# A change to a kernel

A Trainium2 kernel in Tile for eight cores. Each change is traced through the code before it is run; then its result is given, and at the end why.

## The reference

~~~python
import jax, jax.numpy as jnp
from jax import lax
import numpy as np
D_MODEL = 1024
BATCH = 1
SEQ = 1024
DEPTH = 1
HEAD_DIM = 64
N_ATTN_HEADS = 8
N_KV_HEADS = 2
GQA_GROUP = N_ATTN_HEADS // N_KV_HEADS
ATTN_WIDTH = N_ATTN_HEADS * HEAD_DIM
KV_WIDTH = N_KV_HEADS * HEAD_DIM
N_RWKV_HEADS = 8
RWKV_WIDTH = N_RWKV_HEADS * HEAD_DIM
MIX_WIDTH = ATTN_WIDTH + RWKV_WIDTH
WINDOW = 128
BLOCK = 128
DECAY_LORA = 64
ICLR_LORA = 64
GATE_LORA = 128
RWKV_SHIFT_WIDTH = 3 * RWKV_WIDTH + DECAY_LORA + ICLR_LORA + GATE_LORA
IN_WIDTH = ATTN_WIDTH + 2 * KV_WIDTH + RWKV_SHIFT_WIDTH
D_FF = 4 * D_MODEL
RMS_EPS = 1e-6
GN_EPS = 64e-5
L2_EPS = 1e-12
NEG_INF = -1e30
kernel_name = 'hybrid_swa_sink_alibi_rwkv7_block'
def rms_norm(x, g):
    xf = x.astype(jnp.float32)
    y = xf * lax.rsqrt(jnp.mean(xf * xf, axis=-1, keepdims=True) + RMS_EPS)
    return (y * g.astype(jnp.float32)).astype(x.dtype)
def alibi_slopes():
    h = jnp.arange(1, N_ATTN_HEADS + 1, dtype=jnp.float32)
    return jnp.exp2(-8.0 * h / N_ATTN_HEADS)
def sliding_window_attention(q, k, v, sinks):
    B, T = q.shape[0], q.shape[1]
    nb = T // BLOCK
    qb = q.reshape(B, nb, BLOCK, N_KV_HEADS, GQA_GROUP, HEAD_DIM)
    def band(t):
        tp = jnp.pad(t, ((0, 0), (BLOCK, 0), (0, 0), (0, 0)))
        tp = tp.reshape(B, nb + 1, BLOCK, N_KV_HEADS, HEAD_DIM)
        return jnp.concatenate([tp[:, :-1], tp[:, 1:]], axis=2)
    kb, vb = band(k), band(v)
    s = jnp.einsum('bnqkgd,bnskd->bnkgqs', qb, kb).astype(jnp.float32) * (HEAD_DIM ** -0.5)
    qi = jnp.arange(BLOCK)[:, None]
    kj = jnp.arange(2 * BLOCK)[None, :]
    dist = qi - kj + BLOCK
    bias = -alibi_slopes().reshape(N_KV_HEADS, GQA_GROUP, 1, 1) * dist.astype(jnp.float32)
    key_pos = jnp.arange(nb)[:, None] * BLOCK + jnp.arange(2 * BLOCK)[None, :] - BLOCK
    valid = ((dist >= 0) & (dist < WINDOW))[None] & (key_pos >= 0)[:, None, :]
    s = jnp.where(valid[None, :, None, None], s + bias, NEG_INF)
    sink = sinks.astype(jnp.float32).reshape(1, 1, N_KV_HEADS, GQA_GROUP, 1, 1)
    m = jnp.maximum(jnp.max(s, axis=-1, keepdims=True), sink)
    e = jnp.exp(s - m)
    p = e / (jnp.sum(e, axis=-1, keepdims=True) + jnp.exp(sink - m))
    o = jnp.einsum('bnkgqs,bnskd->bnqkgd', p.astype(vb.dtype), vb)
    return o.reshape(B, T, ATTN_WIDTH)
def rwkv7_recurrence(r, w, k, v, a, b):
    B, _, H, N = r.shape
    def step(S, inp):
        rt, wt, kt, vt, at, bt = inp
        sa = jnp.einsum('bhij,bhj->bhi', S, at)
        S = S * wt[:, :, None, :] + sa[..., None] * bt[:, :, None, :] + vt[..., None] * kt[:, :, None, :]
        return S, jnp.einsum('bhij,bhj->bhi', S, rt)
    xs = tuple(jnp.moveaxis(t, 1, 0) for t in (r, w, k, v, a, b))
    S0 = jnp.zeros((B, H, N, N), jnp.float32)
    _, y = lax.scan(step, S0, xs)
    return jnp.moveaxis(y, 0, 1)
def rwkv7_time_mix(xr, xk, xv, xw, xa, xg, w0, w2, a0, a2, g2, k_k, k_a, r_k, ln_w, ln_b):
    out_dtype = xr.dtype
    f = lambda t: t.astype(jnp.float32)
    xr, xk, xv, xw, xa, xg = f(xr), f(xk), f(xv), f(xw), f(xa), f(xg)
    B, T, _ = xr.shape
    heads = lambda t: t.reshape(B, T, N_RWKV_HEADS, HEAD_DIM)
    w_log = -jax.nn.softplus(-(f(w0) + jnp.tanh(xw) @ f(w2))) - 0.5
    decay = jnp.exp(-jnp.exp(w_log))
    a = jax.nn.sigmoid(f(a0) + xa @ f(a2))
    g = jax.nn.sigmoid(xg) @ f(g2)
    kk = heads(xk * f(k_k))
    kk = kk / jnp.maximum(jnp.sqrt(jnp.sum(kk * kk, axis=-1, keepdims=True)), L2_EPS)
    k = xk * (1.0 + (a - 1.0) * f(k_a))
    r_h, k_h, v_h, a_h = heads(xr), heads(k), heads(xv), heads(a)
    y = rwkv7_recurrence(r_h, heads(decay), k_h, v_h, -kk, kk * a_h)
    mu = jnp.mean(y, axis=-1, keepdims=True)
    var = jnp.mean(jnp.square(y - mu), axis=-1, keepdims=True)
    y = ((y - mu) * lax.rsqrt(var + GN_EPS)).reshape(B, T, RWKV_WIDTH) * f(ln_w) + f(ln_b)
    bonus = jnp.sum(r_h * k_h * f(r_k).reshape(N_RWKV_HEADS, HEAD_DIM), axis=-1, keepdims=True) * v_h
    y = (y + bonus.reshape(B, T, RWKV_WIDTH)) * g
    return y.astype(out_dtype)
def setup_float32(seed: int = 0) -> dict:
    key = jax.random.key(0)
    ks = jax.random.split(key, 20)
    f32 = jnp.float32
    L = DEPTH
    def nrm(k, shape, scale):
        return jax.random.normal(k, shape, f32) * scale
    return {
        'x': nrm(ks[0], (BATCH, SEQ, D_MODEL), 1.0),
        'attn_norm_g': 1.0 + nrm(ks[1], (L, D_MODEL), 0.02),
        'w_in': nrm(ks[2], (L, D_MODEL, IN_WIDTH), D_MODEL ** -0.5),
        'attn_sinks': nrm(ks[3], (L, N_ATTN_HEADS), 1.0),
        'rwkv_mu': jax.random.uniform(ks[4], (L, RWKV_SHIFT_WIDTH), f32),
        'w0': jax.random.uniform(ks[5], (L, RWKV_WIDTH), f32, -4.0, 0.0),
        'w2': nrm(ks[6], (L, DECAY_LORA, RWKV_WIDTH), 0.5 * DECAY_LORA ** -0.5),
        'a0': nrm(ks[7], (L, RWKV_WIDTH), 0.1),
        'a2': nrm(ks[8], (L, ICLR_LORA, RWKV_WIDTH), ICLR_LORA ** -0.5),
        'g2': nrm(ks[9], (L, GATE_LORA, RWKV_WIDTH), GATE_LORA ** -0.5),
        'k_k': 0.85 + nrm(ks[10], (L, RWKV_WIDTH), 0.02),
        'k_a': 1.0 + nrm(ks[11], (L, RWKV_WIDTH), 0.02),
        'r_k': nrm(ks[12], (L, RWKV_WIDTH), 0.1),
        'ln_x_w': 1.0 + nrm(ks[13], (L, RWKV_WIDTH), 0.02),
        'ln_x_b': nrm(ks[14], (L, RWKV_WIDTH), 0.02),
        'w_out': nrm(ks[15], (L, MIX_WIDTH, D_MODEL), MIX_WIDTH ** -0.5),
        'mlp_norm_g': 1.0 + nrm(ks[16], (L, D_MODEL), 0.02),
        'w_up': nrm(ks[17], (L, D_MODEL, D_FF), D_MODEL ** -0.5),
        'w_down': nrm(ks[18], (L, D_FF, D_MODEL), D_FF ** -0.5),
        'final_norm_g': 1.0 + nrm(ks[19], (D_MODEL,), 0.02),
    }
def reference_float32(x, attn_norm_g, w_in, attn_sinks, rwkv_mu, w0, w2, a0, a2, g2, k_k, k_a, r_k,
              ln_x_w, ln_x_b, w_out, mlp_norm_g, w_up, w_down, final_norm_g):
    B, T, _ = x.shape
    c1 = ATTN_WIDTH
    c2 = c1 + KV_WIDTH
    c3 = c2 + KV_WIDTH
    r1 = RWKV_WIDTH
    r2 = 2 * RWKV_WIDTH
    r3 = 3 * RWKV_WIDTH
    r4 = r3 + DECAY_LORA
    r5 = r4 + ICLR_LORA
    for l in range(DEPTH):
        h = rms_norm(x, attn_norm_g[l])
        z = h @ w_in[l]
        q = z[..., :c1].reshape(B, T, N_ATTN_HEADS, HEAD_DIM)
        ka = z[..., c1:c2].reshape(B, T, N_KV_HEADS, HEAD_DIM)
        va = z[..., c2:c3].reshape(B, T, N_KV_HEADS, HEAD_DIM)
        attn_out = sliding_window_attention(q, ka, va, attn_sinks[l])
        zr = z[..., c3:]
        zr_prev = jnp.pad(zr, ((0, 0), (1, 0), (0, 0)))[:, :-1]
        zs = zr + (zr_prev - zr) * rwkv_mu[l]
        rwkv_out = rwkv7_time_mix(zs[..., :r1], zs[..., r1:r2], zs[..., r2:r3],
                                  zs[..., r3:r4], zs[..., r4:r5], zs[..., r5:],
                                  w0[l], w2[l], a0[l], a2[l], g2[l], k_k[l], k_a[l], r_k[l],
                                  ln_x_w[l], ln_x_b[l])
        x = x + jnp.concatenate([attn_out, rwkv_out], axis=-1) @ w_out[l]
        h = rms_norm(x, mlp_norm_g[l])
        x = x + jnp.square(jax.nn.relu(h @ w_up[l])) @ w_down[l]
    return rms_norm(x, final_norm_g)
_drawn_inputs = setup_float32
def setup_float32(seed=0):
    import zlib
    import numpy as np
    out = dict(_drawn_inputs(seed))
    spreads = {}
    factors = {'attn_norm_g': 3.44,
     'w2': 3.881,
     'a0': 3.799,
     'k_k': 200.0,
     'k_a': 6.749,
     'ln_x_w': 196.383,
     'ln_x_b': 200.0,
     'mlp_norm_g': 15.977,
     'final_norm_g': 23.154,
     'attn_sinks': 64.0}
    for name, (base, spread) in spreads.items():
        noise = np.random.default_rng([zlib.crc32(name.encode()), seed]).standard_normal(out[name].shape)
        drawn = base * np.exp(spread * noise) if base else spread * noise
        out[name] = __import__('jax').numpy.asarray(drawn.astype(out[name].dtype))
    for name, factor in factors.items():
        out[name] = (out[name] * factor).astype(out[name].dtype)
    return out
def setup_inputs():
    return {k: jnp.asarray(v).astype(jnp.bfloat16) for k, v in setup_float32(0).items()}
def reference(**inputs):
    out = reference_float32(**{k: v.astype(jnp.float32) for k, v in inputs.items()})
    return jax.tree.map(lambda v: v.astype(jnp.bfloat16), out)
~~~

## The kernel

This version passes the check below. Parts that the changes do not touch are left out, as marked.

~~~python
import numpy as np
import ml_dtypes
from concourse import mybir
import concourse.bass as bass
from concourse.libnrt import PhysicalAddress
from concourse.replica_groups import get_dma_mask_from_physical, logical_to_physical_core_id
A = mybir.ActivationFunctionType
O = mybir.AluOpType
X = mybir.AxisListType.X
BF = mybir.dt.bfloat16
F32 = mybir.dt.float32
F16 = mybir.dt.float16
U16 = mybir.dt.uint16
I32 = mybir.dt.int32
GROUPS = [list(range(8))]
CE = -float(np.exp(-0.5))
def input_shard_spec():
    return {}
def _consts():
    bf = ml_dtypes.bfloat16
    i = np.arange(128)
    s, t = i[:, None], i[None, :]
    ident = (s == t)
    strict_u = (s < t)
    incl_u = (s <= t)
    strict_l = (t < s)
    m16 = (s // 16 == t // 16)
    up = []
    for w in (32, 64, 128):
        up.append((s // w == t // w) & (s // (w // 2) != t // (w // 2)) & strict_u)
    bones = np.zeros((128, 2))
    bones[:64, 0] = 1
    bones[64:, 1] = 1
    cent = ident.astype(np.float64) - (s // 64 == t // 64) / 64.0
    idp = (s % 64 == np.arange(64)[None, :])
    b8 = np.zeros((128, 4, 8))
    for p in range(4):
        for hp in range(2):
            b8[64 * hp:64 * hp + 64, p, 2 * p + hp] = 1
    cb = np.concatenate([m16 & strict_l, m16 & strict_u] + up + [idp, bones, cent], axis=1).astype(np.float32).astype(bf)
    ca = np.concatenate([b8.reshape(128, 32).astype(np.float32).astype(bf).view(np.uint16)], axis=1)
    cu = np.concatenate([strict_u, incl_u], axis=1).astype(np.uint16)
    c = np.arange(129)[None, :]
    tri = ((s < c).astype(np.float32) - (s < 64).astype(np.float32)).astype(np.float16)
    qi = np.arange(128)[:, None]
    kj = np.arange(256)[None, :]
    dist = qi - kj + 128
    bias = np.zeros((2, 128, 8, 256), np.float32)
    for e in range(2):
        ok = (dist >= 0) & (dist < 128)
        if e == 0:
            ok = ok & (kj >= 128)
        for h in range(8):
            bias[e, :, [0, 2, 1, 3, 4, 6, 5, 7].index(h), :] = np.where(ok, -(2.0 ** -(h + 1)) * dist, -1e30)
    flag = np.zeros((8, 128, 10), np.float32)
    for c in range(8):
        flag[c, :, c] = 1
        flag[c, :, 8] = c > 0
    cb = np.concatenate([cb.view(np.uint16), cu, incl_u.astype(np.float32).astype(bf).view(np.uint16), (s == (t + 64) % 128).astype(np.float32).astype(bf).view(np.uint16)], axis=1).view(bf)
    ca = np.concatenate([ca, tri.view(np.uint16), np.zeros((128, 1), np.uint16)], axis=1).view(bf)
    return cb, ca, ident.astype(np.float32).astype(bf), flag, bias.astype(bf).reshape(2, 128, 2048)
def kernel(tc, ins, outs):
    nc = tc.nc
    V, S, G, PE, SY = nc.vector, nc.scalar, nc.gpsimd, nc.tensor, nc.sync
    out = outs[0][0]
    cb_np, ca_np, id_np, flag_np, bias_np = _consts()
    ca_d = nc.inline_tensor(ca_np, name="ca_d")
    cb_d = nc.inline_tensor(cb_np, name="cb_d")
    id_d = nc.inline_tensor(id_np, name="id_d")
    flag_d = nc.inline_tensor(flag_np, name="flag_d")
    bias_d = nc.inline_tensor(bias_np, name="bias_d")
    from contextlib import ExitStack
    es = ExitStack()
    with es:
        wp = es.enter_context(tc.sbuf_pool(name="wp", bufs=1))
        cp = es.enter_context(tc.sbuf_pool(name="cp", bufs=1))
        pp = es.enter_context(tc.sbuf_pool(name="pp", bufs=1))
        early_cm = tc.sbuf_pool(name="early", bufs=1)
        sp = early_cm.__enter__()
# ... lines 80 to 82 left out
        def bank(shape, dtype=F32):
            return ps.tile(shape, dtype, name="bk", tag="bk", bufs=4)
        def fbank(shape, dtype=F32):
            return ps.tile(shape, dtype, name="fl", tag="fl", bufs=4)
        def tt(o, a, b, op=O.mult, eng=None):
            (eng or V).tensor_tensor(o, a, b, op=op)
        pid_sp = SY.partition_id()
        x = ins["x"][0]
        xo = cp.tile([128, 1024], BF, name="xo")
        xh = cp.tile([128, 1024], BF, name="xh")
        pos = (pid_sp + 7) // 8
        flag = cp.tile([128, 10], F32, name="flag")
        SY.dma_start(out=xo[:], in_=x[bass.ds(pid_sp * 128, 128), :])
        SY.dma_start(out=xh[:], in_=x[bass.ds(((pid_sp + 7) % 8) * 128, 128), :])
        ident = cp.tile([128, 128], BF, name="ident")
        S.dma_start(out=ident[:], in_=id_d[:, :])
        ident = ident[:]
        prm = cp.tile([32, 128], BF, name="prm")
        prm2 = cp.tile([32, 128], BF, name="prm2")
        rows = lambda ap: ap.rearrange("o (r c) -> (o r) c", c=128)
        S.dma_start(out=prm[0:8, :], in_=rows(ins["attn_norm_g"][:, :]))
        S.dma_start(out=prm[8:22, :], in_=rows(ins["rwkv_mu"][:, :]))
        S.dma_start(out=prm[22:26, :], in_=rows(ins["k_k"][:, :]))
        epst = cp.tile([128, 2], F32, name="epst")
        V.memset(epst[:, 0:1], 1e-6)
        V.memset(epst[:, 1:2], 64e-5)
        mhalf = cp.tile([128, 8], F32, name="mhalf")
        V.memset(mhalf[:], -0.5)
        wl = cp.tile([128, 2, 512], BF, name="wl")
        V.memset(wl[:], 0.0)
        one = cp.tile([1, 128], BF, name="one")
        V.memset(one[:], 1.0)
        w0r = cp.tile([1, 512], BF, name="w0r")
        G.dma_start(out=prm2[8:12, :], in_=rows(ins["k_a"][:, :]))
        G.dma_start(out=prm2[0:8, :], in_=rows(ins["mlp_norm_g"][:, :]))
        G.dma_start(out=prm2[12:16, :], in_=rows(ins["r_k"][:, :]))
        G.dma_start(out=prm2[16:20, :], in_=rows(ins["a0"][:, :]))
        G.dma_start(out=wl[0:64, 0, :], in_=ins["w2"][0])
        G.dma_start(out=wl[64:128, 1, :], in_=ins["a2"][0])
        ca = cp.tile([128, ca_np.shape[1]], BF, name="ca")
        T1r = sp.tile([128, 8, 128], BF, name="T1r")
        T2a = sp.tile([128, 8, 128], BF, name="T2a")
        T2r = sp.tile([128, 8, 128], BF, name="T2r")
        V.memset(T2a[:], 0.0)
        cb = cp.tile([128, cb_np.shape[1]], BF, name="cb")
# ... lines 128 to 137 left out
        wat = sp.tile([128, 8, 768], BF, name="wat")
        wbig = wpool.tile([128, 8, 1792], BF, name="win")
        wi = ins["w_in"][0].rearrange("(k p) c -> p k c", p=128)
        def load_win(c0, c1):
            t, o = (wat, 0) if c0 < 768 else (wbig, 768)
            SY.dma_start(out=t[:, :, c0 - o:c1 - o], in_=wi[:, :, c0:c1])
        load_win(2304, 2560)
        SY.dma_start(out=flag[:], in_=flag_d[bass.ds(pid_sp, 1), :, :].rearrange("o p f -> (o p) f"))
        for j in (2, 3):
            load_win(768 + 256 * j, 1024 + 256 * j)
        SY.dma_start(out=ca[:], in_=ca_d[:, :])
        for j in (0, 1):
            load_win(768 + 256 * j, 1024 + 256 * j)
        SY.dma_start(out=cb[:], in_=cb_d[:, :])
        for j in (4, 5):
            load_win(768 + 256 * j, 1024 + 256 * j)
        for j in (2, 0, 1):
            load_win(256 * j, 256 * j + 256)
        bias = cp.tile([128, 2048], BF, name="bias")
        SY.dma_start(out=bias[:], in_=bias_d[bass.ds(pos, 1), :, :].rearrange("o p f -> (o p) f"))
        g2 = cp.tile([128, 512], BF, name="g2")
        SY.dma_start(out=g2[:], in_=ins["g2"][0])
        sink = cp.tile([128, 8], BF, name="sink")
        SY.dma_start(out=sink[:], in_=ins["attn_sinks"][0:1, :].partition_broadcast(128))
        lnw = cp.tile([128, 512], BF, name="lnw")
        SY.dma_start(out=lnw[:], in_=ins["ln_x_w"][0:1, :].partition_broadcast(128))
        lnb = cp.tile([128, 512], BF, name="lnb")
        SY.dma_start(out=lnb[:], in_=ins["ln_x_b"][0:1, :].partition_broadcast(128))
        fng = cp.tile([128, 1024], BF, name="fng")
        SY.dma_start(out=fng[:], in_=ins["final_norm_g"].rearrange("(o d) -> o d", o=1).partition_broadcast(128))
        wo = wp.tile([128, 8, 1024], BF, name="wo")
        wov = ins["w_out"][0]
        for j in range(2):
            SY.dma_start(out=wo[:, 4 * j:4 * j + 4, :], in_=wov[512 * j:512 * j + 512, :].rearrange("(k p) f -> p k f", p=128))
        wu = wp.tile([128, 8, 4096], BF, name="wu")
        wuv = ins["w_up"][0].rearrange("(k p) f -> p k f", p=128)
        def load_wu(j):
            return SY.dma_start(out=wu[:, :, 512 * j:512 * j + 512], in_=wuv[:, :, 512 * j:512 * j + 512])
        for j in range(3):
            load_wu(j)
        dum = cp.tile([128, 4], F32, name="dum")
        S.activation(dum[:, 0:1], epst[:, 0:1], A.Tanh)
        ss1 = cp.tile([128, 4], F32, name="ss1")
        sst = cp.tile([128, 2], F32, name="sst")
        r1 = cp.tile([128, 2], F32, name="r1")
        jk = wpool.tile([128, 1024], BF, name="jk")
        jk2 = wpool.tile([128, 1024], BF, name="jk2")
        for j, xs in enumerate((xo, xh)):
            S.activation(jk[:, 512 * j:512 * j + 512], xs[:, 0:512], A.Square, scale=1.0 / 32, accum_out=ss1[:, 2 * j:2 * j + 1])
            V.scalar_tensor_tensor(jk2[:, 512 * j:512 * j + 512], xs[:, 512:1024], 1.0 / 1024, xs[:, 512:1024], op0=O.mult, op1=O.mult, accum_out=ss1[:, 2 * j + 1:2 * j + 2])
            V.scalar_tensor_tensor(sst[:, j:j + 1], ss1[:, 2 * j:2 * j + 1], 1e-6, ss1[:, 2 * j + 1:2 * j + 2], op0=O.add, op1=O.add)
        tt(r1[:], sst[:], mhalf[:, 0:2], op=O.pow, eng=G)
        rh = cp.tile([128, 1], F32, name="rh")
        tt(rh[:], r1[:, 1:2], flag[:, 8:9])
        hT = sp.tile([128, 8, 256], BF, name="hT")
        def norm_T(src, rcol, c0, nm):
            xn = wpool.tile([128, 1024], BF, name=nm)
            for hf in range(2):
                V.tensor_scalar(xn[:, 512 * hf:512 * hf + 512], src[:, 512 * hf:512 * hf + 512], rcol, None, op0=O.mult)
                b = bank([128, 4, 128], BF)
                for k in range(4):
                    PE.transpose(b[:, k, :], xn[:, 512 * hf + 128 * k:512 * hf + 128 * k + 128], ident)
                if hf == 0:
                    tt(hT[:, 0:4, c0:c0 + 128], b[:], pT[:, 0:4].unsqueeze(2).to_broadcast([128, 4, 128]))
                else:
                    for k in range(4):
                        S.activation(hT[:, 4 + k, c0:c0 + 128], b[:, k, :], A.Copy, scale=pT[:, 4 + k:5 + k])
        pT = cp.tile([128, 46], F32, name="pT")
        pb = bank([128, 64], BF)
        PE.transpose(pb[:, 0:26], prm[0:26, :], ident[0:26, 0:26])
        V.tensor_copy(pT[:, 0:8], pb[:, 0:8])
        V.tensor_copy(pT[:, 16:34], pb[:, 8:26])
        wb = bank([128, 128])
        for _ in range(30):
            PE.matmul(wb[:], ident, ident, start=True, stop=True, skip_group_check=True)
        norm_T(xo, r1[:, 0:1], 128, "xno")
        norm_T(xh, rh[:], 0, "xnh")
        pb = bank([128, 64], BF)
        PE.transpose(pb[:, 0:20], prm2[0:20, :], ident[0:20, 0:20])
        V.tensor_copy(pT[:, 8:16], pb[:, 0:8])
        V.tensor_copy(pT[:, 34:46], pb[:, 8:20])
        G.dma_start(out=w0r[:], in_=ins["w0"][:, :])
        omm = cp.tile([128, 16], F32, name="omm")
        V.tensor_scalar(omm[:, 0:14], pT[:, 16:30], -1.0, 1.0, op0=O.mult, op1=O.add)
        kng = cp.tile([128, 4], F32, name="kng")
        V.tensor_scalar(kng[:], pT[:, 30:34], -1.0, None, op0=O.mult)
        a0h = cp.tile([128, 4], F32, name="a0h")
        V.tensor_scalar(a0h[:], pT[:, 42:46], 0.5, None, op0=O.mult)
        kc1 = cp.tile([128, 4], F32, name="kc1")
        V.tensor_scalar(kc1[:], pT[:, 34:38], 0.5, None, op0=O.mult)
        kc0 = cp.tile([128, 4], F32, name="kc0")
        V.tensor_scalar(kc0[:], pT[:, 34:38], -0.5, 1.0, op0=O.mult, op1=O.add)
        def proj_shift(c0, M, dst, mucol, bank=bank):
            b = bank([128, 129])
            for k in range(8):
                PE.matmul(b[0:M, :], wbig[:, k, c0 - 768:c0 - 768 + M], hT[:, k, 127:256], start=(k == 0), stop=(k == 7))
            u = wpool.tile([128, 128], F32, name="ush", tag="ush", bufs=4)
            S.activation(u[0:M, :], b[0:M, 1:129], A.Copy, scale=omm[0:M, mucol:mucol + 1])
            V.scalar_tensor_tensor(dst, b[0:M, 0:128], pT[0:M, 16 + mucol:17 + mucol], u[0:M, :], op0=O.mult, op1=O.add)
        xl = sp.tile([128, 128], BF, name="xl")
        xg = sp.tile([128, 128], BF, name="xg")
# ... lines 239 to 241 left out
        zk = wpool.tile([128, 4, 128], BF, name="zk")
        zr = sp.tile([128, 4, 128], BF, name="zr")
        zv = sp.tile([128, 4, 128], BF, name="zv")
        for p in range(4):
            proj_shift(768 + 512 + 128 * p, 128, zk[:, p, :], 4 + p)
        bw = bank([128, 512])
        PE.matmul(bw[:], xl[:], wl[:, 0, :], start=True, stop=False)
        PE.matmul(bw[:], one[:], w0r[:], start=False, stop=True)
        th = wpool.tile([128, 512], F32, name="th")
        S.activation(th[:], bw[:], A.Tanh, scale=0.5)
        sg = wpool.tile([128, 512], F16, name="sg")
        V.tensor_scalar(sg[:], th[:], 0.5, 0.5, op0=O.mult, op1=O.add)
        kr = wpool.tile([128, 4, 128], BF, name="kr")
        sq = wpool.tile([128, 4, 128], BF, name="sq")
        for p in range(4):
            V.tensor_scalar(kr[:, p, :], zk[:, p, :], kng[:, p:p + 1], None, op0=O.mult)
        for p in range(4):
            S.activation(sq[:, p, :], zk[:, p, :], A.Square, scale=kng[:, p:p + 1])
# ... lines 260 to 262 left out
        nv = sp.tile([128, 8], F32, name="nv")
        V.tensor_scalar(nv[:], bs[:], 1e-24, None, op0=O.max)
        nr = sp.tile([128, 8], F32, name="nr")
        nt = sp.tile([128, 8], F32, name="nt")
        V.tensor_scalar(nr[:].bitcast(I32), nv[:].bitcast(I32), -0.5, 1597463007.0, op0=O.mult, op1=O.add)
        nrb = sp.tile([128, 8], BF, name="nrb")
# ... lines 269 to 275 left out
        tha = wpool.tile([128, 4, 128], BF, name="tha")
        for p in range(4):
            S.activation(tha[:, p, :], ba[:, p, :], A.Tanh, scale=0.5, bias=a0h[:, p:p + 1])
        avn = wpool.tile([128, 4, 128], BF, name="avn")
        V.tensor_scalar(avn[:], tha[:], -0.5, -0.5, op0=O.mult, op1=O.add)
        E = wpool.tile([128, 4, 129], BF, name="E")
        En = wpool.tile([128, 4, 129], BF, name="En")
        Ef = sp.tile([128, 4], F32, name="Ef")
        Em = sp.tile([128, 4], F32, name="Em")
        for hf in range(2):
# ... lines 286 to 294 left out
        nrx = sp.tile([128, 8, 64], BF, name="nrx")
# ... lines 296 to 298 left out
        RA = sp.tile([128, 4, 2, 128], BF, name="RA")
        bt = sp.tile([128, 4, 128], BF, name="bt")
        kt = sp.tile([128, 4, 128], BF, name="kt")
        kk = wpool.tile([128, 4, 128], BF, name="kk")
        bb = wpool.tile([128, 4, 128], BF, name="bb")
# ... lines 304 to 307 left out
        def gram(lt, rhs, bank=bank):
            bks = [bank([128, 4, 128]) for _ in range(2)]
            for p in range(4):
                for hp in range(2):
                    R = slice(64 * hp, 64 * hp + 64)
                    PE.matmul(bks[hp][:, p, :], lt(R, p), rhs(R, p), start=True, stop=True)
            return bks
        def ra0(R, p):
            return RA[R, p, 0, :]
        def ra1(R, p):
            return RA[R, p, 1, :]
        def bc(m, n):
            return m.unsqueeze(1).to_broadcast([128, n, 128])
        H = [slice(0, 4), slice(4, 8)]
        bU = gram(lambda R, p: bt[R, p, :], ra0)
        bL = gram(ra0, lambda R, p: bt[R, p, :])
        D = sp.tile([128, 8, 128], BF, name="D")
        DT = sp.tile([128, 8, 128], BF, name="DT")
        T1a = sp.tile([128, 8, 128], BF, name="T1a")
# ... lines 327 to 330 left out
        flip = [0]
        def mm(name, lts, rhs, add=None, d=None):
            d = mat(name) if d is None else d
            for hf in range(2):
# ... lines 335 to 351 left out
        def plus(m):
            return lambda o: m if o is None else m[:, o, :]
        def plusI(o):
            return None if o is None else ident
# ... lines 356 to 361 left out
        kfac = wpool.tile([128, 4, 128], BF, name="kfac")
        for p in range(4):
            G.tensor_scalar(kfac[:, p, :], tha[:, p, :], kc1[:, p:p + 1], kc0[:, p:p + 1], op0=O.mult, op1=O.add)
        kv_ = sp.tile([128, 4, 128], BF, name="kv_")
# ... lines 366 to 368 left out
        dEm = sp.tile([128, 4, 128], BF, name="dEm")
        dEf = sp.tile([128, 4, 128], BF, name="dEf")
        tt(dEm[:], bc(ident, 4), Em[:].unsqueeze(2).to_broadcast([128, 4, 128]), eng=G)
        tt(dEf[:], bc(ident, 4), Ef[:].unsqueeze(2).to_broadcast([128, 4, 128]), eng=G)
        sgx = sp.tile([128, 128], BF, name="sgx")
# ... lines 374 to 378 left out
        rk = mp.tile([128, 4, 128], BF, name="rk")
        pay = mp.tile([128, 2, 4, 64], BF, name="pay")
        pe_ = mp.tile([128, 8, 256], BF, name="pe_")
        pTt = mp.tile([128, 8, 2, 128], BF, name="pTt")
        ob = mp.tile([128, 8, 64], BF, name="ob")
        gs = mp.tile([128, 512], F32, name="gs")
        gl = mp.tile([128, 512], F32, name="gl")
        c0 = mp.tile([128, 8, 64], F32, name="c0")
        c0b = mp.tile([128, 512], BF, name="c0b")
        yg = mp.tile([128, 512], F32, name="yg")
        ro = mp.tile([128, 512], BF, name="ro")
        GT = mp.tile([128, 4, 128], BF, name="GT")
        sqt = [mp.tile([128, 4, 64], BF, name="sqt%d" % hp) for hp in range(2)]
        OT2_ = mp.tile([128, 8, 128], BF, name="OT2")
        WU_, T1x_ = mp.tile([128, 8, 128], BF, name="WU"), mp.tile([128, 8, 128], BF, name="T1x")
        def mat(name):
            if name in ("WU", "T1x"):
                return WU_ if name == "WU" else T1x_
            if name[:2] in ("OT", "XX"):
                return mp.tile([128, 8, 128], BF, name=name)
            return mp.tile([128, 8, 128], BF, name=name, tag="m", bufs=7)
        Q0 = mat("Q0")
        tt(Q0[:], D[:], bc(ident, 8), op=O.add, eng=G)
        OT = []
# ... lines 403 to 406 left out
        def gram_evict(dst, bks, mcol):
            m = bc(cu[:, mcol:mcol + 128], 4)
            for hp in range(2):
                V.copy_predicated(dst[:, H[hp], :], m, bks[hp][:])
        def to_tok(src, nm, rhs):
            d = sp.tile([128, 512], BF, name=nm)
            b = fbank([128, 512])
            for p in range(4):
                PE.matmul(b[:, 128 * p:128 * p + 128], src[:, p, :], rhs(p), start=True, stop=True)
            S.activation(d[:], b[:], A.Copy)
            return d
# ... lines 418 to 420 left out
        XX = mat("XX")
# ... lines 422 to 430 left out
        P = mm("P16", D8T, Q2)
        PT = mm("P16T", Q2, D8T)
# ... lines 433 to 438 left out
        Z = mm("Z32", OT[0], P)
        P2 = mm("P32", PT, Z, plus(P))
        PT2 = mm("P32T", Z, PT, plus(PT))
        dgf = sp.tile([128, 4, 64], F32, name="dgf")
        EfEm = sp.tile([128, 4], F32, name="EfEm")
# ... lines 444 to 451 left out
        WU = mm("WU", PT3, Z3, plus(X1))
# ... lines 453 to 458 left out
        for o in range(8):
            hp, p = o // 4, o % 4
            R = slice(64 * hp, 64 * hp + 64)
# ... lines 462 to 464 left out
        for o in range(8):
            hp, p = o // 4, o % 4
            R = slice(64 * hp, 64 * hp + 64)
# ... lines 468 to 474 left out
        with tc.collective(replica_groups=GROUPS, shared_outs=[rcv], sems=1) as cc:
            (sem,) = cc.sems
            cc.remote_dma_broadcast_einops(rcv, pay[:].rearrange("p a b c -> p (a b c)"), remote_sem=sem, repeat="R p f -> S p R f")
            trig = cc.last_trigger
            cc.wait_inc(sem, 16, acquire=[rcv])
        for j in range(3, 7):
            d = load_wu(j)
            tc.add_manual_dep(d.ins, trig.ins.name, mybir.DependencyInfo(mybir.DependencyClass.Sync, mybir.DependencyReason.DATA), reason="after the state exchange")
        rv = rcv.rearrange("p r (a b c) -> p r a b c", a=2, b=4)
        for o in range(8):
            hp, p = o // 4, o % 4
            R = slice(64 * hp, 64 * hp + 64)
# ... lines 487 to 490 left out
        def gsc(i):
            V.tensor_scalar(GTs[i - 1], GT[:].rearrange("p a b -> p (a b)"), flag[:, i:i + 1], None, op0=O.mult)
        kT = sp.tile([128, 256], BF, name="kT")
# ... lines 494 to 497 left out
        kTx = sp.tile([128, 256], BF, name="kTx")
# ... lines 499 to 501 left out
        qT = sp.tile([128, 4, 128], BF, name="qT")
# ... lines 503 to 507 left out
        va = sp.tile([128, 2, 128], BF, name="va")
# ... lines 509 to 514 left out
        rkb = mp.tile([128, 4, 2], BF, name="rkb")
# ... lines 516 to 522 left out
        bon = mp.tile([128, 8], F32, name="bon")
# ... lines 524 to 527 left out
        zt = mp.tile([128, 512], BF, name="zt")
# ... lines 529 to 537 left out
        def busy(n):
            for _ in range(n):
                PE.matmul(ybf[0][:, 256:384], ident, ident, start=False, stop=False, skip_group_check=True)
# ... lines 541 to 548 left out
        nm = mp.tile([128, 8], F32, name="nm")
        dsum = mp.tile([128, 8], F32, name="dsum")
        sinkf = mp.tile([128, 8], F32, name="sinkf")
        es_ = mp.tile([128, 8], F32, name="es_")
        rin = mp.tile([128, 8], F32, name="rin")
        V.tensor_copy(sinkf[:], sink[:])
        nsink = mp.tile([128, 8], F32, name="nsink")
        V.tensor_scalar(nsink[:], sink[:], -1.0, None, op0=O.mult)
        sb = {}
        def heads(q):
            h0 = 4 * (q // 2) + q % 2
            return (h0, h0 + 2), slice(h0, h0 + 3, 2)
        def score(q):
            sb[q] = b = fbank([128, 2, 256])
            PE.matmul(b[:].rearrange("p a b -> p (a b)"), ident, bias[:, 512 * q:512 * q + 512], start=True, stop=False, skip_group_check=True)
            for hh, h in enumerate(heads(q)[0]):
                R = slice(64 * (h % 2), 64 * (h % 2) + 64)
                ks = kT if h // 4 == h % 2 else kTx
                PE.matmul(b[:, hh, :], qT[R, h // 2, :], ks[R, :], start=False, stop=True, skip_group_check=True)
        def rowmax(q):
            Q = heads(q)[1]
            mx = mp.tile([128, 2], F32, name="mx", tag="mx", bufs=4)
            V.tensor_reduce(mx[:], sb[q][:], axis=X, op=O.max)
            V.scalar_tensor_tensor(nm[:, Q], mx[:], -1.0, nsink[:, Q], op0=O.mult, op1=O.min)
        def expo(q, hh):
            h = heads(q)[0][hh]
            S.activation(pe_[:, h, :], sb[q][:, hh, :], A.Exp, bias=nm[:, h:h + 1], accum_out=dsum[:, h:h + 1])
        def transp(q):
            b = fbank([128, 4, 2, 128], BF)
            for hh in range(4):
                h = 4 * q + hh
                for bl in range(2):
                    PE.transpose(b[:, hh, bl, :], pe_[:, h, 128 * bl:128 * bl + 128], ident)
            V.tensor_copy(pTt[:, 4 * q:4 * q + 4, :, :], b[:])
        mixT = pp.tile([128, 8, 128], BF, name="mixT")
        def attend(q):
            for h in range(4 * q, 4 * q + 4):
                for bl in range(2):
                    PE.matmul(ab[0][:, h, :], pTt[:, h, bl, :], va[:, bl, 64 * q:64 * q + 64], start=(bl == 0), stop=(bl == 1))
        ab = []
        def denom():
            tt(es_[:], sinkf[:], nm[:], op=O.add)
            S.activation(es_[:], es_[:], A.Exp)
            tt(dsum[:], dsum[:], es_[:], op=O.add)
            V.reciprocal(rin[:], dsum[:])
        def attn_out():
            tt(ob[:], ab[0][:], rin[:].unsqueeze(2).to_broadcast([128, 8, 64]))
            b = fbank([128, 4, 128], BF)
            for p in range(4):
                PE.transpose(b[:, p, :], ob[:, 2 * p:2 * p + 2, :].rearrange("p a b -> p (a b)"), ident)
            S.activation(mixT[:, 0:4, :], b[:], A.Copy)
        with tc.manual_schedule(engines={mybir.EngineType.PE, mybir.EngineType.Activation, mybir.EngineType.DVE}):
# ... lines 601 to 607 left out
            SA = [None, None] + [SAm[i // 4][:, 2 * (i % 4):2 * (i % 4) + 2, :].rearrange("p a b -> p (a b)") for i in range(6)]
            def st(R, i, p):
                return rcv[R, 0, 256 + 64 * p:320 + 64 * p] if i == 1 else SA[i][R, 64 * p:64 * p + 64]
            def y_add(i):
                for hp in range(2):
                    R = slice(64 * hp, 64 * hp + 64)
                    for p in range(4):
                        PE.matmul(ybk[hp][:, p, :], GTs[i - 1][R, 128 * p:128 * p + 128], st(R, i, p), start=False, stop=(i == 7), skip_group_check=True)
            def f1():
                rowmax(2)
                expo(1, 0)
            def f2():
                rowmax(3)
                expo(1, 1)
            def f3():
                transp(0)
                expo(2, 0)
            def f4():
                expo(2, 1)
                ab.append(fbank([128, 8, 64]))
            def f5():
                expo(3, 0)
                attend(0)
            def f6():
                expo(3, 1)
                denom()
            fill = [None, f1, f2, f3, f4, f5, f6]
            for i in range(1, 7):
                bks = [bank([128, 256]) for _ in range(2)]
                R1 = slice(64, 128)
                PE.matmul(bks[1][R1, :], ident[R1, R1], rcv[R1, i, 256:512], start=True, stop=False, skip_group_check=True)
                for hp in range(2):
                    R = slice(64 * hp, 64 * hp + 64)
                    for p in range(4):
                        PE.matmul(bks[hp][R, 64 * p:64 * p + 64], rv[R, i, 0, p, :], st(R, i, p), start=(hp == 0), stop=True, skip_group_check=True)
                tt(SA[i + 1][0:64, :], bks[0][0:64, :], rcv[0:64, i, 256:512], op=O.add)
                S.activation(SA[i + 1][64:128, :], bks[1][64:128, :], A.Copy)
                if i > 1:
                    y_add(i - 1)
# ... lines 647 to 650 left out
            load_wu(7)
            mbk = fbank([128, 4, 128])
            xbk = []
            ysq = mp.tile([128, 8], F32, name="ysq")
            yr = mp.tile([128, 8], F32, name="yr")
            def hv(t, hp):
                return t.rearrange("t (p h i) -> t h p i", p=4, h=2)[:, hp]
            def x_id(d):
                PE.matmul(xbk[d // 4][:, d % 4, :], xo[:, 128 * d:128 * d + 128], ident, start=(d % 4 == 0), stop=False, skip_group_check=True)
            def x_at(d):
                for k in range(4):
                    PE.matmul(xbk[d // 4][:, d % 4, :], wo[:, k, 128 * d:128 * d + 128], mixT[:, k, :], start=False, stop=False, skip_group_check=True)
            S.activation(sqt[1][:], ybk[1], A.Square)
            tt(hv(yg[:], 0), ybk[0], hv(gl[:], 0))
            for p in range(4):
                PE.matmul(mbk[:, p, :], c0b[:, 128 * p:128 * p + 128], ident, start=(p == 0), stop=False, skip_group_check=True)
            transp(1)
            S.activation(sqt[0][:], ybk[0], A.Square)
            S.activation(dum[:, 2:3], rin[:, 0:1], A.Sqrt)
            xbk.append(bank([128, 4, 128]))
            xbk.append(bank([128, 4, 128]))
            for d in range(4):
                x_id(d)
            busy(10)
            V.tensor_reduce(ysq[:, 4:8], sqt[1][:], axis=X, op=O.add)
            attend(1)
            tt(hv(yg[:], 1), ybk[1], hv(gl[:], 1))
            V.tensor_reduce(ysq[:, 0:4], sqt[0][:], axis=X, op=O.add)
            for hp in (1, 0):
                c = slice(4 * hp, 4 * hp + 4)
                S.activation(yr[:, c], ysq[:, c], A.Sqrt, scale=1.0 / 64, bias=epst[:, 1:2])
            for d in range(4, 8):
                x_id(d)
# ... lines 684 to 686 left out
            for hp in (1, 0):
                c = slice(4 * hp, 4 * hp + 4)
                V.reciprocal(yr[:, c], yr[:, c])
                tt(hv(ro[:], hp), hv(yg[:], hp), yr[:, c].unsqueeze(2).to_broadcast([128, 4, 64]))
            for d in range(4):
                x_at(d)
            for p in range(4):
                PE.matmul(mbk[:, p, :], ro[:, 128 * p:128 * p + 128], ident, start=False, stop=True, skip_group_check=True)
            V.tensor_copy(mixT[:, 4:6, :], mbk[:, 0:2, :])
            S.activation(mixT[:, 6:8, :], mbk[:, 2:4, :], A.Copy)
            for d in range(4, 8):
                x_at(d)
        mid_cm.__exit__(None, None, None)
        early_cm.__exit__(None, None, None)
        sp = es.enter_context(tc.sbuf_pool(name="late", bufs=1, reuse_waits="tile"))
        wdv = ins["w_down"][0].rearrange("(k p) f -> p k f", p=128)
        wd = [[sp.tile([128, 4, 512], BF, name="wd%d_%d" % (j, hf)) for j in range(8)] for hf in range(2)]
        for hf in range(2):
            for j in range(8):
                SY.dma_start(out=wd[hf][j][:], in_=wdv[:, 4 * j:4 * j + 4, 512 * hf:512 * hf + 512])
        h2 = sp.tile([128, 8, 128], BF, name="h2")
        x1T = sp.tile([128, 8, 128], BF, name="x1T")
        for hf in range(2):
            for i in range(4):
                d = 4 * hf + i
                for k in range(4, 8):
                    PE.matmul(xbk[hf][:, i, :], wo[:, k, 128 * d:128 * d + 128], mixT[:, k, :], start=False, stop=(k == 7), skip_group_check=True)
            if hf == 0:
                tt(h2[:, 0:4, :], xbk[0][:], pT[:, 8:12].unsqueeze(2).to_broadcast([128, 4, 128]))
            else:
                tt(h2[:, 4:6, :], xbk[1][:, 0:2, :], pT[:, 12:14].unsqueeze(2).to_broadcast([128, 2, 128]))
                for i in range(2, 4):
                    S.activation(h2[:, 4 + i, :], xbk[1][:, i, :], A.Copy, scale=pT[:, 12 + i:13 + i])
        for hf in range(2):
            S.activation(x1T[:, H[hf], :], xbk[hf][:], A.Copy)
        aT = sp.tile([128, 32, 128], BF, name="aT")
        x1 = sp.tile([128, 1024], F32, name="x1")
        ss2 = sp.tile([128, 1], F32, name="ss2")
        r2 = sp.tile([128, 1], F32, name="r2")
        jk = sp.tile([128, 1024], BF, name="jkl")
        for f in range(8):
            b = bank([128, 4, 128])
            for i in range(4):
                for k in range(8):
                    c = 512 * f + 128 * i
                    PE.matmul(b[:, i, :], wu[:, k, c:c + 128], h2[:, k, :], start=(k == 0), stop=(k == 7))
            rl = sp.tile([128, 4, 128], F32, name="rl", tag="rl", bufs=2)
            S.activation(rl[:], b[:], A.Relu)
            tt(aT[:, 4 * f:4 * f + 4, :], rl[:], rl[:])
            if f == 1:
                b = bank([128, 1024], BF)
                for k in range(8):
                    PE.transpose(b[:, 128 * k:128 * k + 128], x1T[:, k, :], ident)
                V.tensor_copy(x1[:], b[:])
                S.activation(jk[:], x1[:], A.Square, accum_out=ss2[:])
                V.tensor_scalar(r2[:], ss2[:], 1.0 / 1024, 1e-6, op0=O.mult, op1=O.add)
                V.reciprocal(r2[:], r2[:])
        x2 = sp.tile([128, 1024], F32, name="x2")
        ss3 = sp.tile([128, 3], F32, name="ss3")
        b3 = sp.tile([128, 1], F32, name="b3")
        r3 = sp.tile([128, 1], F32, name="r3")
        xg2 = sp.tile([128, 1024], BF, name="xg2")
        fo = sp.tile([128, 1024], BF, name="fo")
        pieces = [(0, 512), (512, 256), (768, 256)]
        for n, (c0_, w) in enumerate(pieces):
            c = slice(c0_, c0_ + w)
            b = bank([128, 512])
            for f in range(32):
                PE.matmul(b[:, 0:w], aT[:, f, :], wd[c0_ // 512][f // 4][:, f % 4, c0_ % 512:c0_ % 512 + w], start=(f == 0), stop=(f == 31))
            V.scalar_tensor_tensor(x2[:, c], b[:, 0:w], r2[:], x1[:, c], op0=O.mult, op1=O.add)
            S.activation(jk[:, c], x2[:, c], A.Square, accum_out=ss3[:, n:n + 1])
            tt(xg2[:, c], x2[:, c], fng[:, c])
            if n == 0:
                V.tensor_scalar(b3[:], ss3[:, 0:1], 1.0 / 1024, 1e-6, op0=O.mult, op1=O.add)
            elif n == 1:
                V.scalar_tensor_tensor(b3[:], ss3[:, 1:2], 1.0 / 1024, b3[:], op0=O.mult, op1=O.add)
        S.activation(r3[:], ss3[:, 2:3], A.Sqrt, scale=1.0 / 1024, bias=b3[:])
        V.reciprocal(r3[:], r3[:])
        S.activation(fo[:, 0:256], xg2[:, 0:256], A.Copy, scale=r3[:])
        V.tensor_scalar(fo[:, 256:1024], xg2[:, 256:1024], r3[:], None, op0=O.mult)
        SY.dma_start(out=out[0:128, :], in_=fo[:])
        every = wu[:, 0:2, :].rearrange("p a (b f) -> p (a b) f", f=1024)
        W = 256
        with tc.collective(replica_groups=GROUPS, shared_outs=[wu[:]], sems=4) as cc:
            sems = cc.sems
            for arm in tc.SwitchCoreId([mybir.EngineType.Pool], n=128):
                me = arm.logical % 8
                base = arm.logical - me
                if me == 0:
                    n = sum(bin(get_dma_mask_from_physical(logical_to_physical_core_id(base + r, 0), int(arm))).count("1") for r in range(1, 8))
                    cc.wait_entry_barrier(synchronizes=[every])
                    for j in range(4):
                        cc.wait_inc(sems[j], n, acquire=[every[:, 1:8, W * j:W * j + W]])
                else:
                    t = logical_to_physical_core_id(base, 0)
                    pa = PhysicalAddress.from_phys(t, node_id=0)
                    mask = get_dma_mask_from_physical(int(arm), t)
                    for j in range(4):
                        c = slice(W * j, W * j + W)
                        cc.remote_dma(every[:, me, c], fo[:, c], remote_sem=sems[j], pid=pa.pnc, routing_id=pa.rid, dma_engine_mask=mask)
        orv = out.rearrange("(r p) f -> p r f", p=128)
        for j in range(4):
            c = slice(W * j, W * j + W)
            SY.dma_start(out=orv[:, 1:8, c], in_=every[:, 1:8, c])
~~~

## The check

Each version is built for the chip and then run in the instruction-level simulator with its race detector on. The run must end, and the outputs must be finite and agree with the reference within bounds. A version can fail by a data race, a semaphore race, a deadlock, NaN or inf, wrong values, a read of memory that it has not written, or a refusal by the build. The simulator fills memory that was never written with NaN and refuses most reads of bytes that still belong to an earlier tile. Tile gives a tile its slot at its first write; tiles of one tag take their slots in the order in which the code first writes them, while other ready work may be reordered; a deadlock over slots is found when the kernel is built. The race detector takes semaphore waits and drains, with what follows from them, as order. Queue order serves between TensorE's matmuls and transposes, except in the row-tile case below; on another engine it does not order a compute instruction's write after an earlier compute instruction's read, whatever the distance. It also counts as data races, when nothing orders them, two engines on one PSUM bank and 32-partition quadrant, reads included; two matmuls from different row tiles of one tiling mode into one bank and quadrant; and two Pool instructions in which different Q7 cores both read or both write the same 16 partitions, the cores being counted from each operand's start partition. A wait on an engine's compute instruction covers its earlier compute instructions. Most reads of SBUF or PSUM bytes last written under another tensor's name are refused, padding included.

## Change 1, to the kernel above

~~~diff
--- before.py
+++ after.py
@@ -66,6 +66,8 @@
     cb_np, ca_np, id_np, flag_np, bias_np = _consts()
     ca_d = nc.inline_tensor(ca_np, name="ca_d")
     cb_d = nc.inline_tensor(cb_np, name="cb_d")
+    pm = np.arange(128) % 64
+    fold_d = nc.inline_tensor((pm[:, None] == pm[None, :]).astype(np.float32), name="fold_d")
     id_d = nc.inline_tensor(id_np, name="id_d")
     flag_d = nc.inline_tensor(flag_np, name="flag_d")
     bias_d = nc.inline_tensor(bias_np, name="bias_d")
@@ -163,8 +165,11 @@
         SY.dma_start(out=lnw[:], in_=ins["ln_x_w"][0:1, :].partition_broadcast(128))
         lnb = cp.tile([128, 512], BF, name="lnb")
         SY.dma_start(out=lnb[:], in_=ins["ln_x_b"][0:1, :].partition_broadcast(128))
-        fng = cp.tile([128, 1024], BF, name="fng")
-        SY.dma_start(out=fng[:], in_=ins["final_norm_g"].rearrange("(o d) -> o d", o=1).partition_broadcast(128))
+        fng = cp.tile([128, 512], BF, name="fng")
+        for g in range(2):
+            SY.dma_start(out=fng[64 * g:64 * g + 64, :], in_=ins["final_norm_g"].rearrange("(o d) -> o d", o=1)[:, 512 * g:512 * g + 512].partition_broadcast(64))
+        fold = cp.tile([128, 128], F32, name="fold")
+        SY.dma_start(out=fold[:], in_=fold_d[:, :])
         wo = wp.tile([128, 8, 1024], BF, name="wo")
         wov = ins["w_out"][0]
         for j in range(2):
@@ -700,10 +705,9 @@
         early_cm.__exit__(None, None, None)
         sp = es.enter_context(tc.sbuf_pool(name="late", bufs=1, reuse_waits="tile"))
         wdv = ins["w_down"][0].rearrange("(k p) f -> p k f", p=128)
-        wd = [[sp.tile([128, 4, 512], BF, name="wd%d_%d" % (j, hf)) for j in range(8)] for hf in range(2)]
-        for hf in range(2):
-            for j in range(8):
-                SY.dma_start(out=wd[hf][j][:], in_=wdv[:, 4 * j:4 * j + 4, 512 * hf:512 * hf + 512])
+        wd = [sp.tile([128, 4, 1024], BF, name="wd%d" % j) for j in range(8)]
+        for j in range(8):
+            SY.dma_start(out=wd[j][:], in_=wdv[:, 4 * j:4 * j + 4, :])
         h2 = sp.tile([128, 8, 128], BF, name="h2")
         x1T = sp.tile([128, 8, 128], BF, name="x1T")
         for hf in range(2):
@@ -721,8 +725,8 @@
             S.activation(x1T[:, H[hf], :], xbk[hf][:], A.Copy)
         aT = sp.tile([128, 32, 128], BF, name="aT")
         x1 = sp.tile([128, 1024], F32, name="x1")
-        ss2 = sp.tile([128, 1], F32, name="ss2")
-        r2 = sp.tile([128, 1], F32, name="r2")
+        ss2 = sp.tile([128, 2], F32, name="ss2")
+        r2 = sp.tile([128, 2], F32, name="r2")
         jk = sp.tile([128, 1024], BF, name="jkl")
         for f in range(8):
             b = bank([128, 4, 128])
@@ -734,37 +738,41 @@
             S.activation(rl[:], b[:], A.Relu)
             tt(aT[:, 4 * f:4 * f + 4, :], rl[:], rl[:])
             if f == 1:
-                b = bank([128, 1024], BF)
-                for k in range(8):
-                    PE.transpose(b[:, 128 * k:128 * k + 128], x1T[:, k, :], ident)
-                V.tensor_copy(x1[:], b[:])
-                S.activation(jk[:], x1[:], A.Square, accum_out=ss2[:])
-                V.tensor_scalar(r2[:], ss2[:], 1.0 / 1024, 1e-6, op0=O.mult, op1=O.add)
+                b = bank([128, 2, 4, 128], BF)
+                for q in range(2):
+                    for k in range(8):
+                        g = k // 4
+                        PE.transpose(b[64 * g:64 * g + 64, q, k % 4, :], x1T[:, k, 64 * q:64 * q + 64], ident)
+                V.tensor_copy(x1[:], b[:].rearrange("p q a b -> p (q a b)"))
+                for q in range(2):
+                    S.activation(jk[:, 512 * q:512 * q + 512], x1[:, 512 * q:512 * q + 512], A.Square, accum_out=ss2[:, q:q + 1])
+                b = bank([128, 2])
+                PE.matmul(b[:], fold[:], ss2[:], start=True, stop=True)
+                V.tensor_scalar(r2[:], b[:], 1.0 / 1024, 1e-6, op0=O.mult, op1=O.add)
                 V.reciprocal(r2[:], r2[:])
         x2 = sp.tile([128, 1024], F32, name="x2")
-        ss3 = sp.tile([128, 3], F32, name="ss3")
-        b3 = sp.tile([128, 1], F32, name="b3")
-        r3 = sp.tile([128, 1], F32, name="r3")
+        ss3 = sp.tile([128, 2], F32, name="ss3")
+        r3 = sp.tile([128, 2], F32, name="r3")
         xg2 = sp.tile([128, 1024], BF, name="xg2")
-        fo = sp.tile([128, 1024], BF, name="fo")
-        pieces = [(0, 512), (512, 256), (768, 256)]
-        for n, (c0_, w) in enumerate(pieces):
-            c = slice(c0_, c0_ + w)
-            b = bank([128, 512])
+        fo = [sp.tile([128, 512], BF, name="fo%d" % q) for q in range(2)]
+        orv = out.rearrange("(r p) f -> p r f", p=128)
+        for q in range(2):
+            bq = bank([128, 512])
             for f in range(32):
-                PE.matmul(b[:, 0:w], aT[:, f, :], wd[c0_ // 512][f // 4][:, f % 4, c0_ % 512:c0_ % 512 + w], start=(f == 0), stop=(f == 31))
-            V.scalar_tensor_tensor(x2[:, c], b[:, 0:w], r2[:], x1[:, c], op0=O.mult, op1=O.add)
-            S.activation(jk[:, c], x2[:, c], A.Square, accum_out=ss3[:, n:n + 1])
-            tt(xg2[:, c], x2[:, c], fng[:, c])
-            if n == 0:
-                V.tensor_scalar(b3[:], ss3[:, 0:1], 1.0 / 1024, 1e-6, op0=O.mult, op1=O.add)
-            elif n == 1:
-                V.scalar_tensor_tensor(b3[:], ss3[:, 1:2], 1.0 / 1024, b3[:], op0=O.mult, op1=O.add)
-        S.activation(r3[:], ss3[:, 2:3], A.Sqrt, scale=1.0 / 1024, bias=b3[:])
-        V.reciprocal(r3[:], r3[:])
-        S.activation(fo[:, 0:256], xg2[:, 0:256], A.Copy, scale=r3[:])
-        V.tensor_scalar(fo[:, 256:1024], xg2[:, 256:1024], r3[:], None, op0=O.mult)
-        SY.dma_start(out=out[0:128, :], in_=fo[:])
+                for g in range(2):
+                    PE.matmul(bq[64 * g:64 * g + 64, :], aT[:, f, 64 * q:64 * q + 64], wd[f // 4][:, f % 4, 512 * g:512 * g + 512], start=(f == 0), stop=(f == 31), skip_group_check=True)
+            c = slice(512 * q, 512 * q + 512)
+            V.scalar_tensor_tensor(x2[:, c], bq[:], r2[:, q:q + 1], x1[:, c], op0=O.mult, op1=O.add)
+            S.activation(jk[:, c], x2[:, c], A.Square, accum_out=ss3[:, q:q + 1])
+            tt(xg2[:, c], x2[:, c], fng[:])
+            b = fbank([128, 1])
+            PE.matmul(b[:], fold[:], ss3[:, q:q + 1], start=True, stop=True)
+            S.activation(r3[:, q:q + 1], b[:], A.Sqrt, scale=1.0 / 1024, bias=epst[:, 0:1])
+            V.reciprocal(r3[:, q:q + 1], r3[:, q:q + 1])
+            V.tensor_scalar(fo[q][:, 0:256], xg2[:, 512 * q:512 * q + 256], r3[:, q:q + 1], None, op0=O.mult)
+            S.activation(fo[q][:, 256:512], xg2[:, 512 * q + 256:512 * q + 512], A.Copy, scale=r3[:, q:q + 1])
+            for g in range(2):
+                S.dma_start(out=orv[64 * q:64 * q + 64, 0, 512 * g:512 * g + 512], in_=fo[q][64 * g:64 * g + 64, :])
         every = wu[:, 0:2, :].rearrange("p a (b f) -> p (a b) f", f=1024)
         W = 256
         with tc.collective(replica_groups=GROUPS, shared_outs=[wu[:]], sems=4) as cc:
@@ -783,8 +791,9 @@
                     mask = get_dma_mask_from_physical(int(arm), t)
                     for j in range(4):
                         c = slice(W * j, W * j + W)
-                        cc.remote_dma(every[:, me, c], fo[:, c], remote_sem=sems[j], pid=pa.pnc, routing_id=pa.rid, dma_engine_mask=mask)
-        orv = out.rearrange("(r p) f -> p r f", p=128)
+                        cc.remote_dma(every[:, me, c], fo[j // 2][:, W * (j % 2):W * (j % 2) + W], remote_sem=sems[j], pid=pa.pnc, routing_id=pa.rid, dma_engine_mask=mask)
         for j in range(4):
             c = slice(W * j, W * j + W)
-            SY.dma_start(out=orv[:, 1:8, c], in_=every[:, 1:8, c])
+            for g in range(2):
+                o = 512 * g + W * (j % 2)
+                SY.dma_start(out=orv[64 * (j // 2):64 * (j // 2) + 64, 1:8, o:o + W], in_=every[64 * g:64 * g + 64, 1:8, c])
~~~

### Trace

1. The diff, hunk by hunk.
- `fold_d`: a new inline fp32 [128,128] DRAM constant, 1 where the partition indices agree mod 64.
- `fng` shrinks to [128,512] bf16 and is filled by two 64-partition DMAs. `fold` is a new fp32 [128,128] tile in `cp`.
- `wd`: eight [128,4,1024] tiles in place of sixteen [128,4,512], with eight DMAs on SY.
- `ss2`, `r2` become [128,2].
- The `f == 1` block: 16 transposes into `b` [128,2,4,128] bf16, a copy, two Squares, an fp32 fold matmul into a second `bk` bank, then `r2`.
- The down projection: two trips q of 64 matmuls into `bq`, a fold matmul into an `fl` bank, `fo` as two [128,512] tiles, and four output DMAs on the ACT queue. `pieces` and `b3` go, and `orv` moves up.
- Collective sources become `fo[j // 2]`, and the final gather becomes eight DMAs.

2. `fold_d` and `fold`. `pm` is 0..63 repeated twice, so row p has ones at p%64 and p%64+64. The matrix is symmetric, so lhsT orientation does not matter. `SY.dma_start(out=fold[:], in_=fold_d[:, :])` writes all bytes, fp32 to fp32, so no cast arises on a hardware queue. Both fold matmuls read the tile under that name and come later. Closed.

3. `fng`. For g=0, partitions 0..63 receive final_norm_g[0:512]; for g=1, partitions 64..127 receive [512:1024]. Each side is 64 by 512, and a source may repeat. The only reader is `tt(xg2[:, c], x2[:, c], fng[:])`, where c is 512 wide. Does partition p then need column half p//64? Step 6 settles that layout. Space: `fng` gives back 1024 bytes per partition and `fold` takes 512, so `cp` shrinks.

4. `wd`. Old bytes per partition: 16 x 4096 = 65536. New: 8 x 8192 = 65536. Tile j holds k rows 4j..4j+3 with all 1024 columns. The reader uses `wd[f // 4][:, f % 4, 512 * g:512 * g + 512]`: f=0 gives tile 0 row 0, f=17 gives tile 4 row 1, f=31 gives tile 7 row 3. All are in range. The slots lie over memory of closed pools, and `reuse_waits="tile"` stays, so each DMA waits for the old tiles under it; those are read by work that needs no `wd`. No cycle.

5. Slots in the `f == 1` block. `bk` has four buffers. First-write order is xbk[0], xbk[1], f0, f1, transposes, fold, f2, and so on. Can f2, queued behind the fold bank, block something the fold needs? The fold matmul needs `ss2`, which needs the Squares, which need `x1`, which needs the V copy out of the transpose bank. The transposes need `x1T`, made by ACT from `xbk`. None of these needs f2. The transpose bank takes xbk's place or a free one, once the h2 and `x1T` readers finish. No deadlock over slots.

6. Layout of the transposes. `PE.transpose(b[64 * g:64 * g + 64, q, k % 4, :], x1T[:, k, 64 * q:64 * q + 64], ident)` has input [128,64], identity [128,128] and output [64,128], bf16 as the input dtype requires. Trips: q=0,k=0 goes to partitions 0..63, columns 0..127; q=0,k=5 goes to partitions 64..127, block 1; q=1,k=7 goes to partitions 64..127, block 3 of q=1. The tile is 2*4*128*2 = 2048 bytes, exactly one bank. Thus partition 64g+t, column 512q+c holds token 64q+t, model column 512g+c. This is the layout `fng` needs.

7. Transposes in one bank. A bf16 transpose clears bits as `first_mm` does and overwrites, by the Trainium skill's PSUM page, and data stays in place. Innermost runs of 128 start on 4-byte boundaries, so pairs are aligned words. All inputs span 128 partitions, so there is one row tile; only column tiles differ (0 and 64), and these may write different quadrants of a bank. The only reader is `V.tensor_copy`, and all 8 blocks x 128 partitions are written before it. Holds.

8. The statistics. `ss2[:, q]` is a sum over 512 columns of one half. The fold adds partitions t and t+64, which carry the same token, so both halves receive the full 1024-column sum. `r2` is 1/(sum/1024+1e-6), the square of the rsqrt, as relu squared demands. The matmul has fp32 on both sides, M=128, N=2; VectorE reads one PSUM tensor of 4-byte elements. No value is read unwritten, since both accumulator columns are filled.

9. Accumulation in `bq`. For f=0, g=0 starts on partitions 0..63; then f=0, g=1 starts on 64..127. Does the second start wipe the first group's bits? Both groups are open in one bank. The Trainium skill's PSUM page states that the zero region is the bank times the 32-partition quadrants written: quadrants 0-1 for g=0, 2-3 for g=1. So f=1,g=0 adds onto f=0,g=0. f=16 and f=31 go the same way. `skip_group_check=True` covers the group test. K is 128 for all of them, so one row tile; output starts 0 and 64 are legal column tiles for M=64. The output is 512 fp32, one bank.

10. Values after `bq`. Row 64g+t is token 64q+t times columns 512g.., and `x1[:, c]` and `r2[:, q]` match in token and column. `V.scalar_tensor_tensor` has one PSUM input, an SBUF scalar and an SBUF tensor, all starting at partition 0. `ss3` is folded; `r3` = 1/sqrt(sum/1024 + epst 1e-6), matching RMS_EPS. `epst[:, 0:1]` was written by memset.

11. The `fl` bank in the tail. `fbank([128, 1])` is the first `fl` tile after `mbk`. Earlier holders (`ab`, score tiles, `mbk`) have their last readers in the mixing stage, before h2, so slots free without the tail. ACT alone reads this bank, V alone reads `bq`. While the q=0 fold is pending, q=1 matmuls use a different bank. No two engines meet in one bank and quadrant without a data dependency.

12. `fo`. V writes columns 0..255 and ACT 256..511: disjoint, complete. `orv[64 * q:64 * q + 64, 0, 512 * g:512 * g + 512]` is 64 x 512, and the source rows 64g.. match. Four DMAs cover block r=0 once; the gather writes r=1..7 only, so DRAM ranges do not overlap. The DMAs follow both writers through Tile's dependencies.

13. The collective. j=0 sends fo[0] columns 0..255, j=1 fo[0] 256..511, j=2 fo[1] 0..255, j=3 fo[1] 256..511. Each is [128,256], as before, into `every[:, me, 256j..]`. Mask, semaphore and count n are untouched: one message per sender per semaphore. Gather at j=3, g=1: o=512+256=768, tokens 64..127, from partitions 64..127 columns 768..1023; that is fo[1], half 1, model columns 768..1023. Correct. At j=0, g=0: tokens 0..63, columns 0..255. Correct; shapes are [64,7,256] on both sides.

14. Names and removals. `orv` is defined once, before both uses. `pieces`, `b3` and `wd[hf][j]` have no remaining printed reader. The removed SY output DMA carried no wait another line needs. Pool `ps` is opened in lines left out, but `bank` serves this stage in code around the edit too.

15. Weighing. No fault follows from the printed lines. The riskiest new access is the pair of interleaved accumulation groups in `bq`; it closes on `bq[64 * g:64 * g + 64, :]`, which puts them in separate quadrants. The fp32 fold matmuls are a smaller risk on the builder side. The forecast is that the version passes.

Verdict before the run: it passes the check (chance of passing: 87 in 100).

### Result

The version passed the check.

## Why change 1 passed

A near version gave wrong values:

~~~text
AssertionError: relative error 6.833602e-01 > 2e-2
assert 0.6833602072435344 < 0.02
~~~

From that version to this one (the hunks that bear on the fault; 5 others are left out):

~~~diff
--- before.py
+++ after.py
@@ -735,39 +739,39 @@
             tt(aT[:, 4 * f:4 * f + 4, :], rl[:], rl[:])
             if f == 1:
-                b = bank([128, 1024], BF)
-                for k in range(8):
-                    PE.transpose(b[:, 128 * k:128 * k + 128], x1T[:, k, :], ident)
-                V.tensor_copy(x1[:], b[:])
-                S.activation(jk[:], x1[:], A.Square, accum_out=ss2[:])
-                V.tensor_scalar(r2[:], ss2[:], 1.0 / 1024, 1e-6, op0=O.mult, op1=O.add)
+                b = bank([128, 2, 4, 128], BF)
+                for q in range(2):
+                    for k in range(8):
+                        g = k // 4
+                        PE.transpose(b[64 * g:64 * g + 64, q, k % 4, :], x1T[:, k, 64 * q:64 * q + 64], ident)
+                V.tensor_copy(x1[:], b[:].rearrange("p q a b -> p (q a b)"))
+                for q in range(2):
+                    S.activation(jk[:, 512 * q:512 * q + 512], x1[:, 512 * q:512 * q + 512], A.Square, accum_out=ss2[:, q:q + 1])
+                b = bank([128, 2])
+                PE.matmul(b[:], fold[:], ss2[:], start=True, stop=True)
+                V.tensor_scalar(r2[:], b[:], 1.0 / 1024, 1e-6, op0=O.mult, op1=O.add)
                 V.reciprocal(r2[:], r2[:])
         x2 = sp.tile([128, 1024], F32, name="x2")
-        ss3 = sp.tile([128, 3], F32, name="ss3")
-        b3 = sp.tile([128, 1], F32, name="b3")
-        r3 = sp.tile([128, 1], F32, name="r3")
+        ss3 = sp.tile([128, 2], F32, name="ss3")
+        r3 = sp.tile([128, 2], F32, name="r3")
         xg2 = sp.tile([128, 1024], BF, name="xg2")
-        fo = sp.tile([128, 1024], BF, name="fo")
-        pieces = [(0, 512), (512, 256), (768, 256)]
-        for n, (c0_, w) in enumerate(pieces):
-            c = slice(c0_, c0_ + w)
-            b = bank([128, 512])
+        fo = [sp.tile([128, 512], BF, name="fo%d" % q) for q in range(2)]
+        orv = out.rearrange("(r p) f -> p r f", p=128)
+        for q in range(2):
+            bq = bank([128, 512])
             for f in range(32):
-                if n == 0:
-                    for g in range(2):
-                        PE.matmul(b[64 * g:64 * g + 64, 0:w], aT[:, f, 0:64], wd[g][f // 4][:, f % 4, c0_ % 512:c0_ % 512 + w], start=(f == 0), stop=(f == 31), skip_group_check=True)
-                else:
-                    PE.matmul(b[:, 0:w], aT[:, f, :], wd[c0_ // 512][f // 4][:, f % 4, c0_ % 512:c0_ % 512 + w], start=(f == 0), stop=(f == 31))
-            V.scalar_tensor_tensor(x2[:, c], b[:, 0:w], r2[:], x1[:, c], op0=O.mult, op1=O.add)
-            S.activation(jk[:, c], x2[:, c], A.Square, accum_out=ss3[:, n:n + 1])
-            tt(xg2[:, c], x2[:, c], fng[:, c])
-            if n == 0:
-                V.tensor_scalar(b3[:], ss3[:, 0:1], 1.0 / 1024, 1e-6, op0=O.mult, op1=O.add)
-            elif n == 1:
-                V.scalar_tensor_tensor(b3[:], ss3[:, 1:2], 1.0 / 1024, b3[:], op0=O.mult, op1=O.add)
-        S.activation(r3[:], ss3[:, 2:3], A.Sqrt, scale=1.0 / 1024, bias=b3[:])
-        V.reciprocal(r3[:], r3[:])
-        S.activation(fo[:, 0:256], xg2[:, 0:256], A.Copy, scale=r3[:])
-        V.tensor_scalar(fo[:, 256:1024], xg2[:, 256:1024], r3[:], None, op0=O.mult)
-        SY.dma_start(out=out[0:128, :], in_=fo[:])
+                for g in range(2):
+                    PE.matmul(bq[64 * g:64 * g + 64, :], aT[:, f, 64 * q:64 * q + 64], wd[f // 4][:, f % 4, 512 * g:512 * g + 512], start=(f == 0), stop=(f == 31), skip_group_check=True)
+            c = slice(512 * q, 512 * q + 512)
+            V.scalar_tensor_tensor(x2[:, c], bq[:], r2[:, q:q + 1], x1[:, c], op0=O.mult, op1=O.add)
+            S.activation(jk[:, c], x2[:, c], A.Square, accum_out=ss3[:, q:q + 1])
+            tt(xg2[:, c], x2[:, c], fng[:])
+            b = fbank([128, 1])
+            PE.matmul(b[:], fold[:], ss3[:, q:q + 1], start=True, stop=True)
+            S.activation(r3[:, q:q + 1], b[:], A.Sqrt, scale=1.0 / 1024, bias=epst[:, 0:1])
+            V.reciprocal(r3[:, q:q + 1], r3[:, q:q + 1])
+            V.tensor_scalar(fo[q][:, 0:256], xg2[:, 512 * q:512 * q + 256], r3[:, q:q + 1], None, op0=O.mult)
+            S.activation(fo[q][:, 256:512], xg2[:, 512 * q + 256:512 * q + 512], A.Copy, scale=r3[:, q:q + 1])
+            for g in range(2):
+                S.dma_start(out=orv[64 * q:64 * q + 64, 0, 512 * g:512 * g + 512], in_=fo[q][64 * g:64 * g + 64, :])
         every = wu[:, 0:2, :].rearrange("p a (b f) -> p (a b) f", f=1024)
         W = 256
~~~

The riskiest point is that each 64-partition range now carries one column half, set by `g`, and a token set that changes with `q`. Row 64g+t, column block q must hold token 64q+t and model columns 512g onward in every operand.

It is kept right by `PE.matmul(bq[64 * g:64 * g + 64, :], aT[:, f, 64 * q:64 * q + 64], wd[f // 4][:, f % 4, 512 * g:512 * g + 512]`. It agrees with the transpose into `b[64 * g:64 * g + 64, q, k % 4, :]`, with `r2[:, q:q + 1]` and with `x1[:, c]`.

The near version split only the `n == 0` piece: both g used `aT[:, f, 0:64]`, with weights `wd[g]`. Rows 64 to 127 then held tokens 0 to 63, model columns 512 to 1023, while `x1[:, c]`, `r2[:]` and `fng[:, c]` still took them as tokens 64 to 127, columns 0 to 511. The wrong `x2` also fed `ss3`, so `r3` was wrong for those rows across all columns. Finite wrong values fit the relative error 6.833602e-01; the message names no row.

The deciding rule, that operands added elementwise must share one layout, comes from the code. The interleaved starts are safe by the PSUM page: the zero region is the bank times the quadrants written, 0-1 against 2-3. The near version used those starts too.

The trace in hindsight. The forecast was right. Steps 6 and 10 decided it: they fix row 64g+t, column 512q+c as token 64q+t, model column 512g+c, and carry that through `bq`, `x1` and `r2`. Steps 9 and 13 close the shared bank and the gather. A sentence of the trace is false: step 11 calls `fbank([128, 1])` the first `fl` tile after `mbk`, but `transp(1)`, called after the first matmuls into `mbk`, takes an `fl` tile as well. That tile is read by the `V.tensor_copy` into `pTt` within the mixing stage, so the step's conclusion about free slots stands. Recounted: 16 transposes, 64 matmuls per q, 65536 bytes of `wd` before and after, a 2048-byte transpose tile, and o = 768 at j=3, g=1. Steps 4 and 5 partly lean on pool placement and slots whose lines are left out, and step 14 on the unseen `ps`. The pass settles the doubt over fp32 fold matmuls in the builder and over slot deadlock; a chip run is not run.

To carry over. When a matmul's output partitions are split between token and column halves, write down token and column for each row of every operand combined with it, from the residual and the scale through to the output DMA, and check that all of them changed together.
